# A change to a kernel

A Trainium2 kernel in raw Bass. Each change is traced through the code before it is run; then its result is given, and at the end why.

## The inputs

From the reference program:

~~~python
D_MODEL = 1024
BATCH = 1
SEQ = 256
DEPTH = 2
N_MIXERS = 2
N_RET_LAYERS = (DEPTH + 1) // 2
N_MLA_LAYERS = DEPTH // 2
MIX_WIDTH = D_MODEL
MEM_LEN = 256
MEM_HEADS = 4
MEM_HEAD_DIM = 64
MEM_WIDTH = MEM_HEADS * MEM_HEAD_DIM
TOK_WIDTH = MIX_WIDTH - MEM_WIDTH
RET_HEADS = 6
RET_DK = 128
RET_DV = TOK_WIDTH // RET_HEADS
RET_CHUNK = 128
RET_IN = 4 * TOK_WIDTH + MEM_WIDTH
MLA_HEADS = 6
MLA_NOPE = 64
MLA_ROPE = 32
MLA_DV = TOK_WIDTH // MLA_HEADS
MLA_Q_RANK = 256
MLA_KV_RANK = 128
MLA_IN = MLA_Q_RANK + MLA_KV_RANK + MLA_ROPE + MEM_WIDTH
MLA_SCALE = (MLA_NOPE + MLA_ROPE) ** -0.5
Q_BLOCK = 128
D_FF = 2816
FFN_RES_WEIGHT = 0.5
ROPE_THETA = 10000.0
NORM_EPS = 1e-6
MIX_WIDTH_2 = D_MODEL
ATTN_HEADS = 8
ATTN_HEAD_DIM = 64
ATTN_DIM = ATTN_HEADS * ATTN_HEAD_DIM
CONV_DIM = D_MODEL // 4
CONV_WIDTH = 3
POOL_WINDOWS = (2, 4, 8, 16)
N_POOL_GROUPS = len(POOL_WINDOWS)
POOL_DIM = D_MODEL // 4
POOL_GD = POOL_DIM // N_POOL_GROUPS
RMS_EPS = 1e-6
def setup_inputs(seed=0):
    out = dict(first_inputs(seed))
    for name, value in second_inputs(seed + 1).items():
        if name != "x":
            out[name + "_2"] = value
    return out
def setup_inputs(seed=0):
    import zlib
    import numpy as np
    out = dict(_drawn_inputs(seed))
    spreads = {}
    factors = {'mem_norm': 6.028,
     'ret_head_norm': 7.554,
     'mla_q_norm': 4.536,
     'mla_kv_norm': 3.075,
     'pool_scale_2': 3.431}
    for name, (base, spread) in spreads.items():
        noise = np.random.default_rng([zlib.crc32(name.encode()), seed]).standard_normal(out[name].shape)
        drawn = base * np.exp(spread * noise) if base else spread * noise
        out[name] = __import__('jax').numpy.asarray(drawn.astype(out[name].dtype))
    for name, factor in factors.items():
        out[name] = (out[name] * factor).astype(out[name].dtype)
    return out
~~~

## The kernel

This version passes the check below. Parts that the changes do not touch are left out, as marked.

~~~python
import math
from contextlib import ExitStack
import numpy as np
import concourse.bass as bass
from concourse import mybir
P = 128
S = 256
T = S // P
D = 1024
KD = D // P
FF = 2816
SLOT = 2048
SC = SLOT // KD
RING = 3
CHUNKS = FF // SC
EPS = 1e-6
HEADS_R, HEADS_M, NOPE, ROPE, DV = 6, 6, 64, 32, 128
QR, KVR = 256, 128
QKW = NOPE + ROPE
MH, MD = 4, 64
TOK = 768
AH, AD = 8, 64
# ... lines 23 to 70 left out
def build(nc, ins, out):
# ... lines 72 to 74 left out
    with ctx:
        sb = lambda name, shape, dt=f32: ctx.enter_context(nc.sbuf_tensor(name, shape, dt))
        ps = lambda name, n: ctx.enter_context(nc.psum_tensor(name, [P, n], f32))
        sem = lambda name: ctx.enter_context(nc.semaphore(name))
        raw = sb("raw", [P, RING, SLOT])
        w_hi = sb("w_hi", [P, RING, SLOT], f32r)
        w_lo = sb("w_lo", [P, RING, SLOT], f32r)
        x = sb("x", [P, T, D])
        xn = sb("xn", [P, T, D])
        h_hi = sb("h_hi", [P, KD, S], f32r)
        h_lo = sb("h_lo", [P, KD, S], f32r)
        m_hi = sb("m_hi", [P, KD, S], f32r)
        m_lo = sb("m_lo", [P, KD, S], f32r)
# ... lines 88 to 92 left out
        stat = sb("stat", [P, 32])
# ... lines 94 to 96 left out
        mk_T = sb("mk_T", [P, 2, 2, S])
        mv = sb("mv", [P, 2, 2, S])
# ... lines 99 to 109 left out
            def take(self, *shape):
                n = int(np.prod(shape))
                v = big[:, self.at:self.at + n]
                self.at += n
                assert self.at <= BIG
                if len(shape) == 2:
                    v = v.rearrange("p (a b) -> p a b", a=shape[0])
                if len(shape) == 3:
                    v = v.rearrange("p (a b c) -> p a b c", a=shape[0], b=shape[1])
                return v
# ... lines 120 to 122 left out
        r_v, r_g = ar.take(T, TOK), ar.take(T, TOK)
# ... lines 124 to 129 left out
        silu_g, act = af.take(2 * S), af.take(2 * S)
# ... lines 131 to 139 left out
        c_nat = am.take(T, QR + KVR)
        kr = am.take(T, ROPE)
# ... lines 142 to 146 left out
        s_v = as_.take(T, AH * AD)
# ... lines 148 to 163 left out
        c_hi, c_lo = h_hi[:, 0:3, :], h_lo[:, 0:3, :]
        hgain = sb("hgain", [P, TOK])
        bank0, bank1 = ps("bank0", 512), ps("bank1", 512)
        down = [ps("down0", 1024), ps("down1", 1024)]
        bank6, bank7 = ps("bank6", 512), ps("bank7", 512)
        gemm_bank = [bank0, bank1]
        mid = [down[0][:, 0:512], down[0][:, 512:1024], down[1][:, 0:512], down[1][:, 512:1024]]
        ukv_banks = [bank0, bank1, bank6, bank7, mid[0], mid[1]]
# ... lines 172 to 178 stand in the diff
        square, update = sem("square"), sem("update")
        post_ss, post_rs, x_new = sem("post_ss"), sem("post_rs"), sem("x_new")
        post_sq = sem("post_sq")
        diag_ready, row_mm, row_ready = sem("diag_ready"), sem("row_mm"), sem("row_ready")
        gate_out, gate_scaled, trig_scaled = sem("gate_out"), sem("gate_scaled"), sem("trig_scaled")
        pre_ss, pre_rs, pre_xn = sem("pre_ss"), sem("pre_rs"), sem("pre_xn")
        turned, h_hi_done, h_lo_done = sem("turned"), sem("h_hi_done"), sem("h_lo_done")
        const_in, x_in, mem_in, small_in = sem("const_in"), sem("x_in"), sem("mem_in"), sem("small_in")
        pre_in, post_in = sem("pre_in"), sem("post_in")
        out_done = sem("out_done")
        dve_link, pool_link, act_link = sem("dve_link"), sem("pool_link"), sem("act_link")
        ang_ready, trig_ready, table_ready = sem("ang_ready"), sem("trig_ready"), sem("table_ready")
        expo_ready, decay_ready = sem("expo_ready"), sem("decay_ready")
        evac = sem("evac")
        rope_swapped, rope_cos, roped = sem("rope_swapped"), sem("rope_cos"), sem("roped")
        g_scaled = sem("g_scaled")
        r_scores, r_decayed, r_out, r_copied = sem("r_scores"), sem("r_decayed"), sem("r_out"), sem("r_copied")
        r_var, r_rs_ready, r_mix = sem("r_var"), sem("r_rs_ready"), sem("r_mix")
        m_turned, m_hi_done, m_lo_done = sem("m_turned"), sem("m_hi_done"), sem("m_lo_done")
        a_scores, a_max, a_exp, a_norm = sem("a_scores"), sem("a_max"), sem("a_exp"), sem("a_norm")
        a_turned, a_probT, a_out, a_hi, a_lo = (sem(n) for n in ("a_turned", "a_probT", "a_out", "a_hi", "a_lo"))
        c_ss, c_rs, c_xn = sem("c_ss"), sem("c_rs"), sem("c_xn")
        c_turned, c_hi_done, c_lo_done = sem("c_turned"), sem("c_hi_done"), sem("c_lo_done")
        uq_mm, uq_out, ukv_mm, ukv_out = sem("uq_mm"), sem("uq_out"), sem("ukv_mm"), sem("ukv_out")
        qk_ready, qk_turned, qk_T = sem("qk_ready"), sem("qk_turned"), sem("qk_T")
        s_z, s_abs, s_ln, s_lk = sem("s_z"), sem("s_abs"), sem("s_ln"), sem("s_lk")
        s_cs, s_min, s_exp, s_out, s_hi, s_lo = (sem(n) for n in ("s_cs", "s_min", "s_exp", "s_out", "s_hi", "s_lo"))
        conv_done, conv_hi, conv_lo = sem("conv_done"), sem("conv_hi"), sem("conv_lo")
        pool_d, pool_mm, pool_hi, pool_lo = sem("pool_d"), sem("pool_mm"), sem("pool_hi"), sem("pool_lo")
        pool_w_zero = sem("pool_w_zero")
        block = ctx.enter_context(nc.Block())
        first_slot, n = [], N_MEM
        for kind in SUBLAYERS:
            first_slot.append(n)
            n += SLOTS_OF[kind]
# ... lines 214 to 219 stand in the diff
        def linker(eng, s):
            count = [0]
            def link(instruction):
                count[0] += 1
                instruction.then_inc(s, 1)
                eng.wait_ge(s, count[0])
            return link
        def cols(w, c0, width):
            return w[:, c0:c0 + width].rearrange("(k p) c -> p k c", p=P)
        @block.sync
        def _(sp):
            def slot(n, src, width=SLOT, at=None):
                r = n % RING
                m = n if at is None else at
                if at is not None or n >= RING:
                    sp.wait_ge(lo_ready, m - RING + 1)
                dst = raw[:, r, 0:width]
                if len(src.shape) == 3:
                    dst = dst.rearrange("p (a b) -> p a b", a=src.shape[1])
                sp.dma_start(dst, src).then_inc(raw_in[r], 16)
# ... lines 240 to 254 left out
            sp.dma_start(c_gain[:, 0:QR], ins["mla_q_norm"][0, :].partition_broadcast(P)).then_inc(small_in, 16)
            sp.dma_start(c_gain[:, QR:QR + KVR], ins["mla_kv_norm"][0, :].partition_broadcast(P)).then_inc(small_in, 16)
# ... lines 257 to 333 left out
        def _(pe):
            mm, tr = nc.tensor.matmul, nc.tensor.transpose
            def take(n, at=None):
                pe.wait_ge(lo_ready, (n if at is None else at) + 1)
# ... lines 338 to 347 left out
            def gemm_cols(n, bank, at=None):
                take(n, at)
                cols_of(n, bank).then_inc(slot_done, 1)
            def gemm_rows_into(n, o, t, k_tiles, width, c0, n_cols, hi, lo):
                r = n % RING
                for i, k in enumerate(k_tiles):
                    c = i * width + c0
                    ts = slice(t * P, (t + 1) * P)
                    first, end = i == 0, i == len(k_tiles) - 1
                    mm(o, hi[:, k, ts], w_hi[:, r, c:c + n_cols], start=first, stop=False)
                    mm(o, hi[:, k, ts], w_lo[:, r, c:c + n_cols], start=False, stop=False)
                    last = mm(o, lo[:, k, ts], w_hi[:, r, c:c + n_cols], start=False, stop=end)
                return last
            def rows_of(n, bank, t, hi=h_hi, lo=h_lo):
                return gemm_rows_into(n, bank[:, t * S:(t + 1) * S], t, range(KD), SC, 0, SC, hi, lo)
            def gemm_rows(n, bank):
                take(n)
# ... lines 365 to 399 stand in the diff
                    last = mm(bank7[:, t * P:(t + 1) * P], cst("ones"), row_diag[:, t, :], start=True, stop=True)
                last.then_inc(row_mm, 1)
            def down_of(n, k0, t, hi, lo, first, end, halves=range(2)):
                r, ts = n % RING, slice(t * P, (t + 1) * P)
                for j in range(2):
                    for part, (a, w) in enumerate(((hi, w_hi), (hi, w_lo), (lo, w_hi))):
                        for c in halves:
                            last = mm(down[t][:, c * 512:(c + 1) * 512], a[:, k0 + j, ts],
# ... lines 408 to 410 left out
            def gemm_down(n, k0, first, at=None, second=lambda: None):
# ... lines 412 to 416 left out
                last.then_inc(slot_done, 1)
            def down_tail(n, k0s, p, ready=lambda i: None):
                for t in range(T):
                    for i in range(TAIL - 1):
# ... lines 421 to 424 left out
                        if t == T - 1:
                            last.then_inc(slot_done, 1)
# ... lines 427 to 430 left out
                    for c in range(2):
                        last = down_of(n + i, k0s[i], t, m_hi, m_lo, False, True, (c,))
                        last.then_inc(*((slot_done, 1) if (t, c) == (T - 1, 1) else (down_done, 1)))
                        if (t, c) == (T - 1, 0) and p <= U:
                            turn(p, 0)
            def turn(p, t):
                for c in range(2):
                    pe.wait_ge(pre_xn, 4 * p + 2 * t + c + 1)
                    for k in range(4):
                        last = tr((bank6, bank7)[c][:, k * P:(k + 1) * P], xn[:, t, (4 * c + k) * P:(4 * c + k + 1) * P], ident)
                    last.then_inc(turned, 1)
# ... lines 442 to 495 left out
            def mem_heads(l, a0):
                for h in range(MH):
                    o = 64 * (h % 2)
                    yield (a0 + h, qm_T[o:o + 64, h // 2, :], mk_T[o:o + 64, l, h // 2, :],
                           lambda kt, h=h: mv[:, l, kt, h * MD:(h + 1) * MD], (o, o + 64))
            evacs = [0]
            def next_bank():
                e = evacs[0]
                evacs[0] += 1
# ... lines 505 to 511 stand in the diff
            bank = next_bank()
            cols_of(3, bank, m_hi, m_lo, tiles=(0,))
            turn(1, 0)
            cols_of(3, bank, m_hi, m_lo, tiles=(1,)).then_inc(slot_done, 1)
            pe.wait_ge(evac, evacs[0] - 1)
            ffns, sticks = 0, 0
            for u, kind in enumerate(SUBLAYERS):
# ... lines 519 to 525 stand in the diff
                        gemm_cols(n, bank0, at)
                        pe.wait_ge(act_lo_done, e + 1 + i)
                        gemm_down(n + 1, 0, False, at + 1)
                        gemm_cols(n + 2, bank1, at + 2)
                    pe.wait_ge(silu_done, e + 1)
                    gemm_cols(b + 2, bank0)
                    pe.wait_ge(prod_done, e + 1)
                    for j in range(2):
                        for t in range(T):
                            last = tr(bank6[:, j * S + t * P:j * S + (t + 1) * P], act[:, t * SC + j * P:t * SC + (j + 1) * P], ident)
                    last.then_inc(act_turned, 1)
                    gemm_cols(b + 3, bank1)
                    pe.wait_ge(act_lo_done, e + 1)
# ... lines 539 to 542 left out
                    for i in range(CHUNKS - TAIL + 1, CHUNKS):
                        pe.wait_ge(gate_out, g0 + i - 1)
                        gemm_cols(n, bank0)
                        pe.wait_ge(prod_done, e + i)
                        gemm_cols(n + 1, bank1)
                        n += 2
                    down_tail(n, range(0, 2 * TAIL, 2), u + 2, lambda i: pe.wait_ge(act_lo_done, e + CHUNKS - TAIL + i + 1))
                    ffns += 1
# ... lines 551 to 557 stand in the diff
                            pe.wait_ge(rope_cos, j - 5)
                        bank = next_bank()
                        take(b + j)
                        for half in range(2):
                            if j < 3 or j >= 10:
# ... lines 563 to 565 left out
                            if half == 1:
                                last.then_inc(slot_done, 1)
                            at = (j, half)
                            if at == (4, 0):
                                pe.wait_ge(evac, N_MEM + 4)
                            if at in SOFT_AT:
                                soft_step(mem, SOFT_AT[at])
                            if at in RET_AT:
                                ret_step(RET_AT[at])
                            if at in TURN_AT:
                                turn_pair(TURN_AT[at])
# ... lines 577 to 583 stand in the diff
                        for k in range(3):
                            bank, kk = (bank6, k) if k < 2 else (bank7, 0)
                            last = tr(bank[:, kk * S + t * P:kk * S + (t + 1) * P], c_nat[:, t, k * P:(k + 1) * P], ident)
                    last.then_inc(c_turned, 1)
                    pe.wait_ge(c_lo_done, 2)
# ... lines 589 to 593 left out
                    last.then_inc(slot_done, 1)
                    pe.wait_ge(evac, evacs[0])
# ... lines 596 to 603 left out
                    last.then_inc(slot_done, 1)
# ... lines 605 to 629 left out
                else:
                    c0 = 4 * sticks
                    def pair_logits(s):
                        wait(pe, s_min, c0 + s - 1)
# ... lines 634 to 640 left out
                    def pair_sums(s):
                        pe.wait_ge(s_lk, c0 + s + 1)
                        tri, ones = cst("tri"), cst("ones")
                        for g in range(2):
                            lk, z = z_lk[:, g, :], mid[2 * (s % 2) + g]
                            mm(z[:, 0:S], tri, lk[:, 0:S], start=False, stop=True, skip_group_check=True)
                            mm(z[:, P:S], ones, lk[:, S:CAUSAL], start=False, stop=True, skip_group_check=True)
                            last = mm(z[:, S:CAUSAL], tri, lk[:, S:CAUSAL], start=False, stop=True, skip_group_check=True)
                        last.then_inc(s_cs, 1)
                    def pair_out(s):
                        pe.wait_ge(s_exp, c0 + s + 1)
                        wait(pe, s_lo, c0 + s - 1)
                        bank = (bank6, bank7)[s % 2]
                        for g in range(2):
                            h = 2 * s + g
                            o = slice(64 * g, 64 * g + 64)
# ... lines 657 to 663 stand in the diff
                    def half_slot(j, tile, bank):
                        if tile == 0:
                            take(b + j)
                        last = cols_of(b + j, bank, tiles=(tile,))
                        if tile == 1:
                            last.then_inc(slot_done, 1)
                    bank = next_bank()
                    half_slot(4, 0, bank)
                    pe.wait_ge(evac, evacs[0] - 1)
                    pair_logits(0)
                    half_slot(4, 1, bank)
                    gemm_cols(b + 5, next_bank())
# ... lines 676 to 682 left out
                    pe.wait_ge(evac, evacs[0] - 1)
# ... lines 684 to 692 left out
                    pe.wait_ge(evac, evacs[0])
# ... lines 694 to 698 left out
                    pe.wait_ge(s_lo, c0 + 2)
                    sticks += 1
                    b += N_STICK
                def second():
# ... lines 703 to 720 left out
        def _(sc):
            act_fn = nc.scalar.activation
            link = linker(sc, act_link)
            def square_sum(src, dst, s, scale, bias):
                junk_free()
                act_fn(junk[:, 0:src.shape[1]], src, ACT.Square, scale=scale, accum_out=dst).then_inc(square, 1)
                squares[0] += 1
                junk_free()
                act_fn(dst, dst, ACT.Copy, bias=bias).then_inc(s, 1)
            def both_halves(parts, dst, s):
                junk_free()
                act_fn(dst, parts[1], ACT.Identity, bias=parts[0]).then_inc(s, 1)
# ... lines 733 to 735 left out
            def high(n, at=None, base=None):
                m = n if at is None else at
                if at is None:
                    sc.wait_ge(raw_in[n % RING], 16 * (n // RING + 1))
                    wait(sc, slot_done, n - RING + 1)
                else:
                    i, n0 = base
                    sc.wait_ge(raw_in[n0 % RING], i * 16 + 16 * (n0 // RING + 1))
                    sc.wait_ge(slot_done, m - RING + 1)
                r = n % RING
                act_fn(w_hi[:, r, :], raw[:, r, :], ACT.Copy).then_inc(hi_ready, 1)
# ... lines 747 to 754 left out
            def scale_of(t):
                return stat[:, 4 + t:5 + t]
            def row_copy():
                rows[0] += 1
                sc.wait_ge(row_mm, rows[0])
                act_fn(row_scale[:, :], bank7[:, 0:S], ACT.Copy).then_inc(row_ready, 1)
            rows = [0]
            def pre_high(p, t):
                dst = m_hi if p == 0 else h_hi
                for c in range(2):
                    sc.wait_ge(turned, 4 * p + 2 * t + c + 1)
                    act_fn(dst[:, 4 * c:4 * c + 4, t * P:(t + 1) * P],
                           (bank6, bank7)[c][:, :].rearrange("p (k t) -> p k t", k=4), ACT.Copy).then_inc(h_hi_done, 1)
            def post_half(u, t, c):
                if (t, c) == (T - 1, 1):
                    sc.wait_ge(slot_done, first_slot[u] + SLOTS_OF[SUBLAYERS[u]])
# ... lines 771 to 773 left out
                parts = [stat[:, i + t:i + t + 1] for i in (10, 14)]
                junk_free()
                act_fn(junk[:, c * 512:(c + 1) * 512], down[t][:, c * 512:(c + 1) * 512], ACT.Square, scale=D ** -0.5 / half,
                       accum_out=parts[c]).then_inc(post_sq, 1)
                sc.wait_ge(post_sq, 4 * u + 2 * t + c + 1)
                if c == 0:
                    act_fn(parts[0], parts[0], ACT.Copy, bias=EPS / half ** 2).then_inc(square, 1)
# ... lines 781 to 799 left out
                pre_high(u + 2, 1)
                pre_sum(u + 2, 1)
            evacs = [0]
            def copy_out(n, dst, func=ACT.Copy, scale=1.0, width=SC):
                sc.wait_ge(slot_done, n + 1)
# ... lines 805 to 810 stand in the diff
                src = gemm_bank[evacs[0] % 2][:, :].rearrange("p (a b) -> p a b", a=2)
                for dst, c0, c1 in dsts:
                    for t in range(T):
                        last = act_fn(dst[:, t, :], src[:, t, c0:c1], func, scale=scale_of(t))
                last.then_inc(evac, 1)
                evacs[0] += 1
            def soft_step(heads, i):
                if 0 <= i - 4 < len(heads):
                    a, _, parts, k = heads[i - 4]
                    sc.wait_ge(a_out, a + 1)
                    act_fn(m_hi[parts, k, :], (bank6, bank7)[a % 2][parts, 0:S], ACT.Copy).then_inc(a_hi, 1)
                if i < len(heads):
                    a, scale, _, _ = heads[i]
                    sc.wait_ge(a_max, a + 1)
                    wait(sc, a_turned, a - 1)
                    for t in range(T):
                        act_fn(prob[:, a % 2, t * S:(t + 1) * S], mid[a % 2][:, t * S:(t + 1) * S], ACT.Exp, bias=sm[:, a % 2, t, 1:2],
                               scale=scale_of(t) if scale is None else scale, accum_out=sm[:, a % 2, t, 2:3]).then_inc(a_exp, 1)
                if 0 <= i - 2 < len(heads):
# ... lines 830 to 832 left out
                    act_fn(prob_T[:, a % 2, :], mid[2 + a % 2], ACT.Copy).then_inc(a_probT, 1)
            def mem_heads(a0):
                return [(a0 + h, None, slice(64 * (h % 2), 64 * (h % 2) + 64), 6 + h // 2) for h in range(MH)]
# ... lines 836 to 838 left out
            high(0)
            high(1)
            pre_high(0, 1)
            high(2)
# ... lines 843 to 849 stand in the diff
                        pre_sum(1, t)
            pre_high(1, 1)
            def tables():
                sc.wait_ge(ang_ready, 1)
                act_fn(trig[:, 0, :], ang[:, 3, :], ACT.Sin).then_inc(trig_ready, 1)
                act_fn(trig[:, 1, :], ang[:, 2, :], ACT.Sin).then_inc(trig_ready, 1)
                sc.wait_ge(expo_ready, HEADS_R)
                act_fn(decay, decay, ACT.Exp).then_inc(decay_ready, 1)
            ffns, sticks = 0, 0
            for u, kind in enumerate(SUBLAYERS):
                b = first_slot[u]
                if kind == "ffn":
                    e, g0 = CHUNKS * ffns, (CHUNKS - 1) * ffns
                    def silu(i):
                        sc.wait_ge(gate_out, g0 + i)
                        act_fn(silu_g, silu_g, ACT.Silu).then_inc(silu_done, 1)
# ... lines 866 to 876 stand in the diff
                    high(b + 4)
                    silu(1)
                    sc.wait_ge(act_turned, ffns + 1)
                    act_fn(m_hi[:, 2:4, :], bank6[:, :].rearrange("p (a b) -> p a b", a=2), ACT.Copy).then_inc(act_hi_done, 1)
                    high(b + 5)
                    high(b + 6)
# ... lines 883 to 902 left out
                else:
                    if kind == "ret":
                        mem = mem_heads(0)
                        def pair_high(p):
                            sc.wait_ge(m_turned, p + 1)
                            act_fn(m_hi[:, 2 * p:2 * p + 2, :], (bank6, bank7)[p % 2][:, :].rearrange("p (k t) -> p k t", k=2),
                                   ACT.Copy).then_inc(m_hi_done, 1)
                        def steps(at):
                            if at in SOFT_AT:
                                soft_step(mem, SOFT_AT[at])
                            if RET_AT.get(at, 0):
                                g = RET_AT[at] - 1
                                sc.wait_ge(r_out, g + 1)
                                act_fn(nat[:, :, g * DV:(g + 1) * DV], mid[2 + g % 2][:, 0:2 * P].rearrange("p (t d) -> p t d", t=2),
                                       ACT.Copy).then_inc(r_copied, 1)
                            if at in TURN_AT:
                                pair_high(TURN_AT[at])
                        for j in range(N_RET):
                            steps((j, 0))
                            if 4 <= j < 10:
                                sc.wait_ge(slot_done, b + j + 1)
                                wait(sc, roped, j - 4)
                                bank = gemm_bank[evacs[0] % 2]
# ... lines 926 to 935 stand in the diff
                                rows_out(b + j, u, [(r_g[:, :, (j - 10) * SC:(j - 9) * SC], 0, SC)], ACT.Silu)
                            steps((j, 1))
# ... lines 938 to 946 stand in the diff
                            square_sum(c_nat[:, t, QR:QR + KVR], stat[:, 18 + t:19 + t], c_ss, KVR ** -0.5, EPS)
                        high(b + 4)
                        copy_out(b + 2, qm_T, scale=MD ** -0.5)
                        sc.wait_ge(c_turned, 1)
                        act_fn(c_hi[:, 0:2, :], bank6[:, :].rearrange("p (a b) -> p a b", a=2), ACT.Copy).then_inc(c_hi_done, 1)
                        act_fn(c_hi[:, 2, :], bank7[:, 0:S], ACT.Copy).then_inc(c_hi_done, 1)
                        high(b + 5)
                        half = HEADS_M * QKW // 2
                        sc.wait_ge(slot_done, b + 4)
                        for t in range(T):
                            for c in range(2):
                                act_fn(q_nat[:, t, c * half:(c + 1) * half], mid[2 * t + c][:, 0:half], ACT.Copy).then_inc(uq_out, 1)
                        high(b + 6)
                        third = HEADS_M * (NOPE + DV) // 3
                        sc.wait_ge(slot_done, b + 5)
                        for t in range(T):
                            for c in range(3):
                                act_fn(kv_nat[:, t, c * third:(c + 1) * third], ukv_banks[3 * t + c][:, 0:third],
                                       ACT.Copy).then_inc(ukv_out, 1)
                        for i in range(6):
                            sc.wait_ge(qk_turned, i + 1)
                            dst = (mq_T if i < 3 else mk2_T)[0:QKW, 2 * (i % 3):2 * (i % 3) + 2, :]
                            act_fn(dst, qk_banks[i][0:QKW, :].rearrange("p (a b) -> p a b", a=2), ACT.Copy).then_inc(qk_T, 1)
                        heads = [(MH + h, QKW ** -0.5, slice(0, P), h) for h in range(HEADS_M)] + mem_heads(MH + HEADS_M)
                        for i in range(len(heads) + 4):
                            soft_step(heads, i)
                            if i == len(heads):
                                high(b + 7)
                        b += N_MLA
# ... lines 976 to 982 stand in the diff
                        high(b + 5)
                        high(b + 6)
                        evacs[0] += N_STICK - 2
                        def pair_exp(s):
                            sc.wait_ge(s_min, c0 + s + 1)
                            wait(sc, s_out, c0 + s)
                            act_fn(z_a, z_abs, ACT.Exp).then_inc(s_exp, 1)
                        def pair_high(s):
                            sc.wait_ge(s_out, c0 + s + 1)
                            act_fn(m_hi[:, s, :], (bank6, bank7)[s % 2][:, 0:S], ACT.Copy).then_inc(s_hi, 1)
                        def pair_log(s):
                            sc.wait_ge(s_z, c0 + s + 1)
                            z = down[s % 2][:, :].rearrange("p (a b) -> p a b", a=2)[:, :, 0:CAUSAL]
                            if s:
                                sc.wait_ge(s_exp, c0 + s)
                            act_fn(z_abs, z, ACT.Abs).then_inc(s_abs, 1)
                            sc.wait_ge(s_abs, 3 * (c0 + s) + 1)
                            act_fn(z_abs, z_abs, ACT.Exp, scale=-1.0).then_inc(s_abs, 1)
                            sc.wait_ge(s_abs, 3 * (c0 + s) + 2)
                            wait(sc, s_lk, c0 + s)
                            act_fn(z_ln, z_abs, ACT.Ln, bias=1.0).then_inc(s_abs, 1)
# ... lines 1004 to 1022 left out
                        for j in range(2):
                            act_fn(m_hi[:, 6 + j, :], bank0[:, j * S:(j + 1) * S], ACT.Copy, scale=small[:, j, 3:4]).then_inc(pool_hi, 1)
                        sc.wait_ge(conv_done, 2 * (sticks + 1))
                        act_fn(m_hi[:, 4:6, :], conv_y, ACT.Copy).then_inc(conv_hi, 1)
# ... lines 1027 to 1034 left out
        def _(ve):
            v = nc.vector
            link = linker(ve, dve_link)
            def low(n, at=None):
                ve.wait_ge(hi_ready, (n if at is None else at) + 1)
                r = n % RING
                v.tensor_tensor(w_lo[:, r, :], raw[:, r, :], w_hi[:, r, :].bitcast(f32), ALU.subtract).then_inc(lo_ready, 1)
            def low_half(n, c):
                ve.wait_ge(hi_ready, n + 1)
                r, h = n % RING, slice(c * SLOT // 2, (c + 1) * SLOT // 2)
                last = v.tensor_tensor(w_lo[:, r, h], raw[:, r, h], w_hi[:, r, h].bitcast(f32), ALU.subtract)
                if c == 1:
                    last.then_inc(lo_ready, 1)
            def pre_scale(p, t):
                ve.wait_ge(pre_in, 16 * (p + 1))
                if p == 0:
                    ve.wait_ge(pre_rs, 2 * p + t + 1)
# ... lines 1052 to 1062 left out
            def diag(u):
                ve.wait_ge(pre_rs, 2 * (u + 1) + 2)
# ... lines 1065 to 1067 left out
            def pre_low(p, t):
                hi, lo = (m_hi, m_lo) if p == 0 else (h_hi, h_lo)
                for c in range(2):
                    ve.wait_ge(h_hi_done, 4 * p + 2 * t + c + 1)
                    sl = (slice(None), slice(4 * c, 4 * c + 4), slice(t * P, (t + 1) * P))
                    v.tensor_tensor(lo[sl], (bank6, bank7)[c][:, :].rearrange("p (k t) -> p k t", k=4),
                                    hi[sl].bitcast(f32), ALU.subtract).then_inc(h_lo_done, 1)
# ... lines 1075 to 1081 left out
            def post_add(u, t):
                ve.wait_ge(post_rs, 2 * u + t + 1)
                for c in range(2):
                    h = slice(c * 512, (c + 1) * 512)
                    ve.wait_ge(update, 4 * u + 2 * t + c + 1)
                    v.scalar_tensor_tensor(x[:, t, h], upd[:, h], stat[:, 12 + t:13 + t], x[:, t, h], ALU.mult, ALU.add).then_inc(x_new, 1)
            def between(u):
                b = first_slot[u] + SLOTS_OF[SUBLAYERS[u]]
                if u + 1 < U:
                    low(b)
# ... lines 1092 to 1094 left out
                if u + 1 == U:
                    post_gained(u, 1, 0)
                    post_gained(u, 1, 1)
                    post_add(u, 1)
                    return
# ... lines 1100 to 1110 stand in the diff
                    diag(u + 1)
            def soft_step(heads, i):
                if 0 <= i - 4 < len(heads):
                    a, _, parts, k = heads[i - 4]
                    ve.wait_ge(a_hi, a + 1)
                    v.tensor_tensor(m_lo[parts, k, :], (bank6, bank7)[a % 2][parts, 0:S], m_hi[parts, k, :].bitcast(f32),
                                    ALU.subtract).then_inc(a_lo, 1)
                if i < len(heads):
                    a, scale, _, _ = heads[i]
                    ve.wait_ge(a_scores, a + 1)
                    link(v.reduce_max(sm[:, a % 2, :, 0], mid[a % 2].rearrange("p (a b) -> p a b", a=2), AX.X))
                    if scale is None:
                        for t in range(T):
                            last = v.tensor_scalar(sm[:, a % 2, t, 1:2], sm[:, a % 2, t, 0:1], stat[:, 4 + t:5 + t], -1.0, ALU.mult, ALU.mult)
# ... lines 1125 to 1176 left out
            ffns, sticks = 0, 0
            for u, kind in enumerate(SUBLAYERS):
                b = first_slot[u]
                if kind == "ffn":
                    e, g0 = CHUNKS * ffns, (CHUNKS - 1) * ffns
                    def gate(i, n):
                        ve.wait_ge(slot_done, n)
                        ve.wait_ge(row_ready, ROWS_BEFORE[u] + 1)
                        ve.wait_ge(prod_done, e + i)
                        v.tensor_tensor(silu_g.rearrange("p (a b) -> p a b", a=2), bank0[:, :].rearrange("p (a b) -> p a b", a=2),
                                        row_scale[:, :].unsqueeze(1).broadcast_to([P, 2, S]), ALU.mult).then_inc(gate_out, 1)
                    def gate_scale(i):
                        ve.wait_ge(silu_done, e + 1 + i)
                        v.tensor_tensor(silu_g.rearrange("p (a b) -> p a b", a=2), silu_g.rearrange("p (a b) -> p a b", a=2),
                                        row_scale[:, :].unsqueeze(1).broadcast_to([P, 2, S]), ALU.mult).then_inc(gate_scaled, 1)
                    def product(i, n):
                        ve.wait_ge(gate_scaled, g0 + i)
                        ve.wait_ge(slot_done, n)
                        v.tensor_tensor(act, bank1[:, :], silu_g, ALU.mult).then_inc(prod_done, 1)
                    def act_low(i, k0=0):
                        ve.wait_ge(act_hi_done, e + 1 + i)
                        v.tensor_tensor(m_lo[:, k0:k0 + 2, :], act.rearrange("p (a b) -> p a b", a=2),
                                        m_hi[:, k0:k0 + 2, :].bitcast(f32), ALU.subtract).then_inc(act_lo_done, 1)
                    ve.wait_ge(silu_done, e + 1)
# ... lines 1201 to 1207 stand in the diff
                    gate(1, b + 3)
                    ve.wait_ge(act_hi_done, e + 1)
                    v.tensor_tensor(m_lo[:, 2:4, :], bank6[:, :].rearrange("p (a b) -> p a b", a=2),
                                    m_hi[:, 2:4, :].bitcast(f32), ALU.subtract).then_inc(act_lo_done, 1)
                    low(b + 5)
                    gate_scale(1)
                    product(1, b + 4)
                    low(b + 6)
                    act_low(1)
                    low(b + 7)
# ... lines 1218 to 1240 left out
                else:
                    if kind == "ret":
# ... lines 1243 to 1254 left out
                        def gate_pair(p):
# ... lines 1256 to 1264 left out
                            v.tensor_tensor(y, y, r_g[:, :, p * SC:(p + 1) * SC], ALU.mult).then_inc(r_mix, 1)
                        def pair_low(p):
                            ve.wait_ge(m_hi_done, p + 1)
                            v.tensor_tensor(m_lo[:, 2 * p:2 * p + 2, :], (bank6, bank7)[p % 2][:, :].rearrange("p (k t) -> p k t", k=2),
                                            m_hi[:, 2 * p:2 * p + 2, :].bitcast(f32), ALU.subtract).then_inc(m_lo_done, 1)
# ... lines 1270 to 1287 left out
                        for j in range(N_RET):
# ... lines 1289 to 1299 left out
                            if 4 <= j < 10:
                                ve.wait_ge(slot_done, b + j + 1)
# ... lines 1302 to 1304 left out
                                ve.wait_ge(evac, N_MEM + j + 1)
# ... lines 1306 to 1361 left out
                    else:
                        c0 = 4 * sticks
# ... lines 1364 to 1366 left out
                        def slot_out(j):
                            ve.wait_ge(slot_done, b + j + 1)
                            ve.wait_ge(evac, outs + j)
# ... lines 1370 to 1372 left out
                            v.scalar_tensor_tensor(places[j], src, AD ** -0.5 if j in (2, 5) else 1.0,
                                                   row_scale[:, :].unsqueeze(1).broadcast_to([P, 2, S]), ALU.mult, ALU.mult).then_inc(evac, 1)
# ... lines 1375 to 1446 left out
        def _(gp):
# ... lines 1448 to 1490 left out
            for u, kind in enumerate(SUBLAYERS):
                if kind == "ret":
                    for j in range(6):
# ... lines 1494 to 1499 left out
                        dst = (r_q if j < 3 else r_k)[:, 2 * (j % 3):2 * (j % 3) + 2, :]
# ... lines 1501 to 1514 left out
                elif kind == "stick":
# ... lines 1516 to 1518 left out
                    for i, w in enumerate(WINDOWS):
                        src, dst, sh = sums[i], sums[i + 1], w // 2
# ... lines 1521 to 1550 left out
~~~

## The check

Each version is built for the chip and then run in the instruction-level simulator with its race detector on. The run must end, and the outputs must be finite and agree with the reference within bounds. A version can fail by a data race, a semaphore race, a deadlock, NaN or inf, wrong values, a read of memory that it has not written, or a refusal by the build. The simulator fills memory that was never written with NaN and refuses most reads of bytes that still belong to an earlier tile.

## Change 1, to the kernel above

~~~diff
--- before.py
+++ after.py
@@ -172,7 +172,7 @@
         qk_banks = [mid[2], mid[3], bank0, bank1, bank6, bank7]
         raw_in = [sem(f"raw_in{r}") for r in range(RING)]
         hi_ready, lo_ready = sem("hi_ready"), sem("lo_ready")
-        slot_done = sem("slot_done")
+        slot_done, first_half = sem("slot_done"), sem("first_half")
         silu_done, prod_done = sem("silu_done"), sem("prod_done")
         act_hi_done, act_lo_done, act_turned = sem("act_hi_done"), sem("act_lo_done"), sem("act_turned")
         down_done = sem("down_done")
@@ -214,6 +214,8 @@
         N_SLOTS = n
         U = len(SUBLAYERS)
         ROWS_BEFORE = [sum(k != "mla" for k in SUBLAYERS[:u]) for u in range(U)]
+        def side_of(n, s):
+            return s if n % RING < (n + 1) % RING else 1 - s
         def wait(eng, s, value):
             if value > 0:
                 eng.wait_ge(s, value)
@@ -365,35 +367,48 @@
                 for t in range(T):
                     last = rows_of(n, bank, t)
                 last.then_inc(slot_done, 1)
-            def high_passes(n, bank, p, t, hi, lo):
-                pe.wait_ge(hi_ready, n + 1)
-                o, ts = bank[:, t * S:(t + 1) * S], slice(t * P, (t + 1) * P)
+            def high_passes(n, s, bank, p, t, hi, lo):
+                pe.wait_ge(hi_ready, n + s + 1)
+                o, ts = bank[:, side_of(n, s) * SC:(side_of(n, s) + 1) * SC], slice(t * P, (t + 1) * P)
                 for k in range(KD):
-                    c = k * SC
+                    w = w_hi[:, (n + s) % RING, k * SC:(k + 1) * SC]
                     if k % 4 == 0:
                         pe.wait_ge(h_lo_done, 4 * p + 2 * t + k // 4 + 1)
-                    mm(o, hi[:, k, ts], w_hi[:, n % RING, c:c + SC], start=(k == 0), stop=False)
-                    mm(o, lo[:, k, ts], w_hi[:, n % RING, c:c + SC], start=False, stop=False)
-            def low_pass(n, bank, t, hi):
-                take(n)
-                o, ts = bank[:, t * S:(t + 1) * S], slice(t * P, (t + 1) * P)
+                    mm(o, hi[:, k, ts], w, start=(k == 0), stop=False)
+                    mm(o, lo[:, k, ts], w, start=False, stop=False)
+            def low_pass(n, s, bank, t, hi):
+                take(n + s)
+                o, ts = bank[:, side_of(n, s) * SC:(side_of(n, s) + 1) * SC], slice(t * P, (t + 1) * P)
                 for k in range(KD):
-                    c = k * SC
-                    last = mm(o, hi[:, k, ts], w_lo[:, n % RING, c:c + SC], start=False, stop=(k == KD - 1))
+                    last = mm(o, hi[:, k, ts], w_lo[:, (n + s) % RING, k * SC:(k + 1) * SC], start=False, stop=(k == KD - 1))
                 return last
-            def first_slots(p, parts, hi=h_hi, lo=h_lo, second=lambda: None):
+            def both_slots(w, n, k):
+                r = sorted((n % RING, (n + 1) % RING))
+                return w[:, r[0]:r[1] + 1:r[1] - r[0], k * SC:(k + 1) * SC]
+            def high_both(n, bank, p, t, hi, lo):
+                pe.wait_ge(hi_ready, n + 2)
+                o, ts = bank[:, :].rearrange("p (a b) -> p a b", a=2), slice(t * P, (t + 1) * P)
+                for k in range(KD):
+                    if k % 4 == 0:
+                        pe.wait_ge(h_lo_done, 4 * p + 2 * t + k // 4 + 1)
+                    mm(o, hi[:, k, ts], both_slots(w_hi, n, k), start=(k == 0), stop=False)
+                    mm(o, lo[:, k, ts], both_slots(w_hi, n, k), start=False, stop=False)
+            def low_both(n, bank, t, hi, ks=range(KD)):
+                take(n + 1)
+                o, ts = bank[:, :].rearrange("p (a b) -> p a b", a=2), slice(t * P, (t + 1) * P)
+                for k in ks:
+                    last = mm(o, hi[:, k, ts], both_slots(w_lo, n, k), start=False, stop=(k == KD - 1))
+                return last
+            def first_slots(p, n, banks, hi=h_hi, lo=h_lo, second=lambda: None):
                 if p == 0:
                     turn(p, 0)
-                (n0, bank_a), (n1, bank_b) = parts
-                high_passes(n0, bank_a, p, 0, hi, lo)
-                low_pass(n0, bank_a, 0, hi)
+                high_both(n, banks[0], p, 0, hi, lo)
+                low_both(n, banks[0], 0, hi, range(KD // 2))
+                turn(p, 1)
+                low_both(n, banks[0], 0, hi, range(KD // 2, KD)).then_inc(first_half, 1)
                 second()
-                high_passes(n1, bank_b, p, 0, hi, lo)
-                turn(p, 1)
-                low_pass(n1, bank_b, 0, hi)
-                for n, bank in parts:
-                    high_passes(n, bank, p, 1, hi, lo)
-                    low_pass(n, bank, 1, hi).then_inc(slot_done, 1)
+                high_both(n, banks[1], p, 1, hi, lo)
+                low_both(n, banks[1], 1, hi).then_inc(slot_done, 2)
             def spread_scale(u):
                 pe.wait_ge(diag_ready, ROWS_BEFORE[u] + 1)
                 for t in range(T):
@@ -505,7 +520,7 @@
                 wait(pe, evac, e - 1)
                 return gemm_bank[e % 2]
             pe.wait_ge(const_in, 16)
-            first_slots(0, [(n, next_bank()) for n in range(2)], m_hi, m_lo)
+            first_slots(0, 0, [next_bank() for t in range(T)], m_hi, m_lo)
             take(2)
             cols_of(2, next_bank(), m_hi, m_lo).then_inc(slot_done, 1)
             take(3)
@@ -519,7 +534,7 @@
                 b = first_slot[u]
                 if kind == "ffn":
                     e, g0 = CHUNKS * ffns, (CHUNKS - 1) * ffns
-                    first_slots(u + 1, [(b, bank0), (b + 1, bank1)], second=lambda: pe.wait_ge(evac, evacs[0]))
+                    first_slots(u + 1, b, gemm_bank, second=lambda: pe.wait_ge(evac, evacs[0]))
                     spread_scale(u)
                     def chunk(n, i, at=None):
                         pe.wait_ge(gate_out, g0 + i)
@@ -551,7 +566,7 @@
                     continue
                 if kind == "ret":
                     mem = list(mem_heads(0, 0))
-                    first_slots(u + 1, [(b + j, next_bank()) for j in range(2)])
+                    first_slots(u + 1, b, [next_bank() for t in range(T)])
                     spread_scale(u)
                     for j in range(2, N_RET):
                         if 6 <= j < 12:
@@ -577,7 +592,7 @@
                     pe.wait_ge(m_lo_done, 1)
                     b += N_RET
                 elif kind == "mla":
-                    first_slots(u + 1, [(b + j, next_bank()) for j in range(2)])
+                    first_slots(u + 1, b, [next_bank() for t in range(T)])
                     gemm_cols(b + 2, next_bank())
                     pe.wait_ge(c_xn, 2)
                     for t in range(T):
@@ -657,7 +672,7 @@
                             mm(bank[o, 0:S], s_v[:, 0, h * AD:(h + 1) * AD], z_a[:, g, 0:S], start=True, stop=False)
                             last = mm(bank[o, P:S], s_v[:, 1, h * AD:(h + 1) * AD], z_a[:, g, S:CAUSAL], start=False, stop=True)
                         last.then_inc(s_out, 1)
-                    first_slots(u + 1, [(b + j, next_bank()) for j in range(2)])
+                    first_slots(u + 1, b, [next_bank() for t in range(T)])
                     spread_scale(u)
                     for j in (2, 3):
                         gemm_cols(b + j, next_bank())
@@ -805,6 +820,16 @@
                 src = gemm_bank[evacs[0] % 2][:, :].rearrange("p (a b) -> p a b", a=2)[:, :, 0:width]
                 act_fn(dst, src, func, scale=scale).then_inc(evac, 1)
                 evacs[0] += 1
+            def first_out(t, n, p, dsts):
+                sc.wait_ge(*((first_half, p + 1) if t == 0 else (slot_done, n + 2)))
+                if p:
+                    sc.wait_ge(pre_rs, 2 * p + t + 1)
+                bank = gemm_bank[evacs[0] % 2]
+                for dst, s, c0, c1 in dsts:
+                    at = side_of(n, s) * SC
+                    last = act_fn(dst, bank[:, at + c0:at + c1], ACT.Copy, scale=scale_of(t) if p else 1.0)
+                last.then_inc(evac, 1)
+                evacs[0] += 1
             def rows_out(n, u, dsts, func=ACT.Copy):
                 sc.wait_ge(slot_done, n + 1)
                 sc.wait_ge(pre_rs, 2 * (u + 1) + 2)
@@ -843,7 +868,10 @@
             for n in range(N_MEM):
                 if n == 3:
                     pre_high(1, 0)
-                copy_out(n, (mv if n < 2 else mk_T)[:, n % 2, :, :])
+                if n < 2:
+                    first_out(n, 0, 0, [(mv[:, s, n, :], s, 0, SC) for s in range(2)])
+                else:
+                    copy_out(n, mk_T[:, n % 2, :, :])
                 high(n + 3)
                 if n == 1:
                     for t in range(T):
@@ -866,11 +894,12 @@
                     def act_high(i, k0=0):
                         sc.wait_ge(prod_done, e + 1 + i)
                         act_fn(m_hi[:, k0:k0 + 2, :], act.rearrange("p (a b) -> p a b", a=2), ACT.Copy).then_inc(act_hi_done, 1)
-                    sc.wait_ge(slot_done, b + 1)
-                    sc.wait_ge(pre_rs, 2 * (u + 1) + 2)
                     wait(sc, prod_done, e)
+                    at = side_of(b, 0) * SC
                     for t in range(T):
-                        last = act_fn(silu_g[:, t * S:(t + 1) * S], bank0[:, t * S:(t + 1) * S], ACT.Silu, scale=scale_of(t))
+                        sc.wait_ge(*((first_half, u + 2) if t == 0 else (slot_done, b + 2)))
+                        sc.wait_ge(pre_rs, 2 * (u + 1) + t + 1)
+                        last = act_fn(silu_g[:, t * S:(t + 1) * S], gemm_bank[t][:, at:at + SC], ACT.Silu, scale=scale_of(t))
                     last.then_inc(silu_done, 1)
                     high(b + 3)
                     row_copy()
@@ -926,10 +955,12 @@
                                 act_fn(rope_sw[0:64, :], bank[64:P, :], ACT.Copy).then_inc(rope_swapped, 1)
                                 act_fn(rope_sw[64:P, :], bank[0:64, :], ACT.Copy).then_inc(evac, 1)
                                 evacs[0] += 1
+                            elif j < 2:
+                                first_out(j, b, u + 1, [(r_v[:, j, s * SC:(s + 1) * SC], s, 0, SC) for s in range(2)])
+                                if j == 1:
+                                    row_copy()
                             elif j < 3:
                                 rows_out(b + j, u, [(r_v[:, :, j * SC:(j + 1) * SC], 0, SC)])
-                                if j == 1:
-                                    row_copy()
                             elif j == 3:
                                 copy_out(b + j, qm_T, scale=MD ** -0.5)
                             else:
@@ -938,9 +969,9 @@
                             high(b + j + 3)
                         b += N_RET
                     elif kind == "mla":
-                        rows_out(b, u, [(c_nat[:, :, 0:QR], 0, QR)])
+                        first_out(0, b, u + 1, [(c_nat[:, 0, 0:QR], 0, 0, QR), (c_nat[:, 0, QR:QR + KVR], 1, 0, KVR), (kr[:, 0, :], 1, KVR, KVR + ROPE)])
                         high(b + 3)
-                        rows_out(b + 1, u, [(c_nat[:, :, QR:QR + KVR], 0, KVR), (kr, KVR, KVR + ROPE)])
+                        first_out(1, b, u + 1, [(c_nat[:, 1, 0:QR], 0, 0, QR), (c_nat[:, 1, QR:QR + KVR], 1, 0, KVR), (kr[:, 1, :], 1, KVR, KVR + ROPE)])
                         sc.wait_ge(evac, evacs[0])
                         for t in range(T):
                             square_sum(c_nat[:, t, 0:QR], stat[:, 16 + t:17 + t], c_ss, QR ** -0.5, EPS)
@@ -976,7 +1007,7 @@
                     else:
                         c0 = 4 * sticks
                         for j in range(2):
-                            rows_out(b + j, u, [(s_v[:, :, j * SC:(j + 1) * SC], 0, SC)])
+                            first_out(j, b, u + 1, [(s_v[:, j, s * SC:(s + 1) * SC], s, 0, SC) for s in range(2)])
                             if j == 1:
                                 row_copy()
                             high(b + j + 3)
@@ -1100,11 +1131,10 @@
                 pre_scale(u + 2, 0)
                 pre_low(u + 2, 0)
                 post_gained(u, 1, 0)
+                low(b + 1)
                 post_gained(u, 1, 1)
-                low_half(b + 1, 0)
                 post_add(u, 1)
                 pre_scale(u + 2, 1)
-                low_half(b + 1, 1)
                 pre_low(u + 2, 1)
                 low(b + 2)
                 if SUBLAYERS[u + 1] != "mla":
@@ -1201,7 +1231,8 @@
                     ve.wait_ge(slot_done, b + 2)
                     for t in range(T):
                         h = slice(t * S, (t + 1) * S)
-                        last = v.scalar_tensor_tensor(act[:, h], bank1[:, h], stat[:, 4 + t:5 + t], silu_g[:, h], ALU.mult, ALU.mult)
+                        at = side_of(b, 1) * SC
+                        last = v.scalar_tensor_tensor(act[:, h], gemm_bank[t][:, at:at + SC], stat[:, 4 + t:5 + t], silu_g[:, h], ALU.mult, ALU.mult)
                     last.then_inc(prod_done, 1)
                     low(b + 3)
                     low(b + 4)
~~~

### Trace

**Step 1, hunks in order.**
- Semaphores: adds `first_half`.
- Helper: `side_of(n, s)` gives which half of a bank holds slot n+s.
- PE functions: `high_both`/`low_both` read two ring slots of `w_hi`/`w_lo` as one 512-column moving operand. `first_slots` now fills one bank per token tile, increments `first_half` by 1 after tile 0 and `slot_done` by 2 after tile 1, and moves `turn(p, 1)`.
- PE calls (mem, ffn, ret, mla, stick): pass the start slot and two banks.
- ACT: `first_out` drains one tile's bank, with destinations in `mv`, `r_v`, `c_nat`, `kr` and `s_v`.
- ACT in ffn: silu reads `gemm_bank[t][:, at:at + SC]`.
- DVE `between`: `low(b + 1)` replaces two `low_half` calls, before `post_gained(u, 1, 1)`.
- DVE in ffn: the first product reads `gemm_bank[t]` on side 1's half, where it read `bank1`.

**Step 2, ring indices and sides.** With RING = 3: n%3 = 0 gives r = [0, 1], slice `0:2:1`, sides s. n%3 = 1 gives `1:3:1`, sides s. n%3 = 2 gives r = [0, 2], slice `0:3:2`, rows 0 and 2. There slot n is row 2 and lies second, and `side_of(n, 0)` = 1 agrees. The operand is [128, 2, 256], so 512 fp32 outputs fill exactly one 2 KiB bank, the limit of one matmul.

**Step 3, accumulation flags.** For each bank, k = 0 of the hi product has `start=True`, and everything later has `start=False` up to k = 7 of the low pass. The start flag clears the bits of the whole bank, and only one group is open there. `turn(p, 1)`, between k = 3 and k = 4 of `low_both`, writes only bank6 and bank7. Their tile-0 readers are finished, because `high_both` waited at k = 4 for `h_lo_done` at 4p + 2.

**Step 4, do the new counts match?** `first_slots` runs for p = 0 and then for p = u + 1, so `first_half` reaches p + 1. `first_out` waits for p + 1, and ffn waits for u + 2, which is the same number. `slot_done` goes from b to b+2. The wait of `high(b + 3)` is b+1, met by that jump. The `pre_rs` waits are 2p+1 and 2p+2 for tiles 0 and 1. The Trainium skill's overview lists compute semaphore increments as 1; `then_inc(slot_done, 2)` departs from that. No printed builder check shows a refusal, so it remains a small risk.

**Step 5, mem slots.** At n = 0 ACT reads bank0 and writes `mv[:, s, 0, :]` for s = 0, 1. At n = 1 it reads bank1 into `mv[:, s, 1, :]`. The layout is [layer, tile], as `mem_heads` reads it with `mv[:, l, kt, ...]`. The third `next_bank` (e = 2) waits for evac 1, the drain of bank0, and the fourth waits for 2. These reuses are ordered.

**Step 6, can the moved turn deadlock?** PE now needs `take(n + 1)`, lo_ready n+2, before `turn(p, 1)`. In `between`, `low(b + 1)` precedes `pre_scale(u + 2, 1)` and `pre_low(u + 2, 1)`, so DVE does not wait for that turn first. The ACT lines placing `high(b + 1)` are left out, as is the DVE prelude that orders low(1) for p = 0. On the printed lines no cycle forms.

**Step 7, mixers.** In ret, `r_v[:, j, s * SC:(s + 1) * SC]` covers columns 0 to 511 for tile j; slot 2 still uses `rows_out`. In mla, both sides are drained before the evac increment: 256 columns of slot 0, then 128 + 32 of slot 1. With N_RET = 13 and N_MEM = 4, mla starts at evac 17, so tile 0 uses bank1. Both PE and ACT index by evacs % 2, so they agree. In stick, `s_v[:, j, ...]` has the same form. One evac increment per bank guards each later `next_bank`, and all readers of those banks are in `first_out`.

**Step 8, ffn: who still reads bank0 when it is refilled?** Before the change, bank0 held the gate slot for both tiles and bank1 the up slot. ACT's silu was therefore the only first-chunk reader of bank0, and DVE's product the only reader of bank1. PE's waits fit that:
`pe.wait_ge(silu_done, e + 1)`, `gemm_cols(b + 2, bank0)`, `pe.wait_ge(prod_done, e + 1)`.
These lines are unchanged. Now bank0 is tile 0 of gate and up. ACT reads its gate half and then, after bank1's gate half, increments `silu_done`. DVE starts with `ve.wait_ge(silu_done, e + 1)` and `ve.wait_ge(slot_done, b + 2)`, and its t = 0 instruction reads `gemm_bank[0][:, at:at + SC]`, the up half of bank0.

With e = 0, `silu_done` = 1 releases both PE's overwrite of bank0 and DVE's read of it. For b%3 = 0 the DVE read is columns 256:512, and `gemm_cols` fills the bank for both j tiles, those columns included.

**Step 9, does another wait order them?** `gemm_cols` calls `take(b + 2)`, which needs lo_ready b+3. That comes from `low(b + 2)` in `between`, issued on DVE before the ffn product. Only `low(b + 3)` follows `prod_done`, so it gives no cover. `spread_scale` waits on `diag_ready`, also signalled in `between`. `second` waits only on evac, which ffn's product does not increment. The inside of `cols_of` is left out, but its calls carry no chunk or product count. PE's first product wait is after the overwrite, at `gemm_cols(b + 3, bank1)`, too late for bank0.

The Trainium skill's PSUM page says two engines in one bank and quadrant at once raise a collision, whichever columns they touch. Here the bytes also overlap, and PE's write can destroy the up values before DVE reads them.

**Step 10, the neighbours.** ACT and DVE do not collide, since both silu reads precede `silu_done`. bank1 is refilled after `prod_done` and is ordered. Later chunks use `gate` from bank0 and `product` from bank1 as before; the fault is confined to the first chunk of each ffn.

**Step 11, weighing.** The unordered pair, PE's write of bank0 for slot b+2 against DVE's tile-0 product read, exists in every ffn sublayer and is released by a single event. Increment legality and the unseen prelude order are only possible faults. The forecast is a data race on bank0 in the first ffn.

Verdict before the run: it fails with a data race (chance of passing: 5 in 100).

### Result

The version failed with a data race.

~~~text
PsumBankConflict: PSUM bank conflict (core 0): DVE READ(bank0) and the earlier PE WRITE(bank0) both use PSUM bank 0, partitions 0-31, and nothing orders them: the earlier instruction is PE instruction #234 and engine DVE is only synchronized with PE instructions through #224.
Prior Instruction I-911 :  PE Matmult out=[dt.float32@bank0_set:[[512, 128], [1, 256]]] in=[dt.float32r@h_lo_set+512:[[2048, 128], [1, 256]], dt.float32r@w_hi_set+512:[[6144, 128], [1, 128]]] start_tensor_calc=False stop_tensor_calc=False tile_size=(128, 128) tile_position=(0, 0) 
Current Instruction I-9300 : DVE TensorScalarPtr wait:S[slot_done]>=6 out=[dt.float32@big_set+3584:[[11264, 128], [1, 256]]] in=[dt.float32@bank0_set+256:[[512, 128], [1, 256]], dt.float32@stat_set+4:[[32, 128], [1, 1]], dt.float32@big_set+3072:[[11264, 128], [1, 256]]] op0=AluOpType.mult reverse0=False op1=AluOpType.mult reverse1=False apply_transpose=False is_tensor_scalar_addr=False is_scalar_tensor_tensor=True is_tensor_tensor_scan=False negate_second_output=False 
~~~

## Trying a fix

Step 8 found this: DVE's wait `slot_done>=6` gives b = 4; its read, bank0+256, is tile 0's up half, while PE #234 belongs to `gemm_cols(b + 2, bank0)`. PE needs `prod_done` before that refill; the existing wait, moved up, covers both j tiles.

~~~diff
--- before.py
+++ after.py
@@ -544,6 +544,6 @@
                         gemm_cols(n + 2, bank1, at + 2)
                     pe.wait_ge(silu_done, e + 1)
+                    pe.wait_ge(prod_done, e + 1)
                     gemm_cols(b + 2, bank0)
-                    pe.wait_ge(prod_done, e + 1)
                     for j in range(2):
                         for t in range(T):
~~~

The increment of `prod_done` follows both product reads, so the refill comes after DVE has left bank0 in every ffn. The product needs only `silu_done` and `slot_done` at b + 2, both signalled without slot b + 2's matmuls, so no cycle forms. No count changes. The remaining risk is a fault in ret, mla or stick, which the failing run had not reached; their `evac` guards look complete. Chance of passing: 88 in 100.

The patched version passed the check.

The patched version passed, so the moved wait cures the reported race; it was not run on a chip. It orders slightly more than needed: `prod_done` comes after both tiles' products, while bank0 needs only tile 0's read finished. The refill's overlap with the product is given up; the two-slot matmuls remain. The body of `cols_of` is left out, but the pass places PE #234 in `gemm_cols(b + 2, bank0)`, the only call that the patch put behind the wait; its operand `w_hi_set+512` is ring row 0, where slot 6 = b + 2 lies.

## Why change 1 failed

The deciding rule, in the simulator's message and in the Trainium skill's PSUM page, is that two engines may touch one bank and quadrant only in order. The reported pair touches disjoint columns and still conflicts; later writes of the refill reach the columns that DVE reads. Before the change, in the first chunk, DVE's product read bank1, refilled after `prod_done`, and ACT alone read bank0, which `silu_done` covered. By that page a chip can raise a collision and return wrong reads.

The trace in hindsight. The forecast was right, for the right cause; step 8 decided it.
Step 9 has false words. "That comes from `low(b + 2)` in `between`" does not hold for the failing ffn: b = 4 follows the memory slots directly, so no `between` precedes it, and its low and diag lie in left-out lines. "Only `low(b + 3)` follows `prod_done`": `low(b + 4)` to `low(b + 7)` follow too. PE's first product wait stands right after `gemm_cols(b + 2, bank0)`, before the transposes into bank6, and not at `gemm_cols(b + 3, bank1)`; it is too late for bank0 all the same.
The patched version's pass settles step 4's increment of 2 and step 6's prelude doubt for the build and the simulator.

To carry over. When a change alters which data a PSUM bank holds, list again every engine that reads each bank, and check that the waits before its refill cover all of those reads.
